# A change to a kernel

A Trainium2 kernel in raw Bass. Each change is traced through the code before it is run; then its result is given, and at the end why.

## The inputs

From the reference program:

~~~python
D_MODEL = 2048
BATCH = 1
SEQ = 256
DEPTH = 1
MIX_WIDTH = D_MODEL
ATTN_WIDTH = MIX_WIDTH // 2
CONV_WIDTH = MIX_WIDTH - ATTN_WIDTH
N_HEADS = 8
HEAD_DIM = ATTN_WIDTH // N_HEADS
QK_DIM = HEAD_DIM // 2
CONV_K = 3
D_FF = ((8 * D_MODEL + 3 * 256 - 1) // (3 * 256)) * 256
N_BUCKETS = 32
MAX_DISTANCE = 128
Q_BLOCK = 128
NORM_EPS = 1e-6
SUBLN_EPS = 1e-5
IN_COLS = 3 * ATTN_WIDTH + 3 * CONV_WIDTH
N_META = 16
HEAD_DIM_2 = 64
RWKV_HEADS = 16
RWKV_WIDTH = RWKV_HEADS * HEAD_DIM_2
FOX_HEADS = 16
FOX_WIDTH = FOX_HEADS * HEAD_DIM_2
DECAY_LORA = 96
AAA_LORA = 96
GATE_LORA = 256
D_FF_2 = -(-8 * D_MODEL // (3 * 256)) * 256
RMS_EPS = 1e-6
GN_EPS = 64e-5
ATTN_SCALE = HEAD_DIM_2 ** -0.5
RWKV_SPLITS = (RWKV_WIDTH, 2 * RWKV_WIDTH, 3 * RWKV_WIDTH,
               3 * RWKV_WIDTH + DECAY_LORA, 3 * RWKV_WIDTH + DECAY_LORA + AAA_LORA)
RWKV_COLS = 3 * RWKV_WIDTH + DECAY_LORA + AAA_LORA + GATE_LORA
FOX_SPLITS = (FOX_WIDTH, 2 * FOX_WIDTH, 3 * FOX_WIDTH)
def setup_inputs(seed=0):
    out = dict(first_inputs(seed))
    for name, value in second_inputs(seed + 1).items():
        if name != "x":
            out[name + "_2"] = value
    return out
def setup_inputs(seed=0):
    import zlib
    import numpy as np
    out = dict(_drawn_inputs(seed))
    spreads = {}
    factors = {'lambda_q1': 3.548,
     'lambda_q2': 56.63,
     'norm1_g_2': 2.999,
     'rwkv_w2_2': 8.0,
     'rwkv_a0_2': 7.363,
     'rwkv_k_k_2': 64.0,
     'rwkv_k_a_2': 5.288,
     'rwkv_gn_w_2': 30.381,
     'rwkv_gn_b_2': 64.0,
     'fox_q_norm_g_2': 8.0,
     'fox_k_norm_g_2': 8.0,
     'norm2_g_2': 8.0}
    for name, (base, spread) in spreads.items():
        noise = np.random.default_rng([zlib.crc32(name.encode()), seed]).standard_normal(out[name].shape)
        drawn = base * np.exp(spread * noise) if base else spread * noise
        out[name] = __import__('jax').numpy.asarray(drawn.astype(out[name].dtype))
    for name, factor in factors.items():
        out[name] = (out[name] * factor).astype(out[name].dtype)
    return out
~~~

## The kernel

This version passes the check below. Parts that the changes do not touch are left out, as marked.

~~~python
import math
from contextlib import ExitStack
import numpy as np
import concourse.bass as bass
from concourse import mybir
P = 128
D = 2048
SEQ = 256
META = 16
TOK = META + SEQ
KT = D // P
FF = 5632
# ... lines 13 to 20 left out
LANES = 16
RHD = 64
LORA = 96
RWKV_COLS = 3 * 1024 + 2 * LORA + 256
FOX0 = RWKV_COLS
GATE0 = RWKV_COLS + 3 * 1024 + LANES
UNIT_K = 4
UNIT_C = 512
# ... lines 29 to 35 stand in the diff
SUBLN_EPS = 1e-5
GN_EPS = 64e-5
F32 = mybir.dt.float32
F32R = mybir.dt.float32r
# ... lines 40 to 42 left out
def constants():
    p = np.arange(P)
    parts = {}
    parts["ident"] = np.eye(P)
# ... lines 47 to 55 left out
    def sums(n):
        s, t = np.arange(n)[:, None], np.arange(n)[None, :]
        mid = (s <= n // 2 - 1).astype(float)
        incl, excl = (s <= t) - mid, (s < t) - mid
        aux = np.concatenate([mid, 1 - mid, np.ones((n, 1))], axis=1)
        m = np.concatenate([incl, excl, aux], axis=1) * DECAY_SCALE
        return np.concatenate([m, np.zeros((P - n, m.shape[1]))], axis=0)
    parts["sums"] = sums(P)
# ... lines 64 to 70 stand in the diff
    sel[:, 7] = 1
    parts["tile_to_row"] = sel
    parts["causal_tokens"] = s <= t
    dist = 255 - np.arange(SEQ + P - 1)
    n = np.maximum(dist, 0)
    exact = BUCKETS // 2
    nf = np.maximum(n, exact).astype(np.float32)
    large = exact + (np.log(nf / np.float32(exact)) / np.float32(math.log(MAX_DIST / exact))
                     * np.float32(BUCKETS - exact)).astype(np.int32)
    bucket = np.where(n < exact, n, np.minimum(large, BUCKETS - 1))
    hot = np.zeros((P, dist.size))
# ... lines 82 to 84 left out
    at, out = {}, []
    n = 0
    for name, a in parts.items():
        at[name] = (n, n + a.shape[1])
        out.append(a.astype(np.float32))
        n += a.shape[1]
    return np.concatenate(out, axis=1), at
class Order:
    def __init__(self, sem, steps):
        self.sem, self.steps, self.next = sem, {s: n + 1 for n, s in enumerate(steps)}, 0
        assert len(self.steps) == len(steps)
    def did(self, step):
        self.next += 1
        assert self.steps[step] == self.next, (step, self.steps[step], self.next)
        return self.sem, 1
    def after(self, step):
        return self.sem, self.steps[step]
# ... lines 102 to 110 left out
def transformer_pair_kernel(nc, a, out, table_at):
    ctx = ExitStack()
    with ctx:
        sb = lambda name, shape, dt=F32: ctx.enter_context(nc.sbuf_tensor(name, shape, dt))
        sem = lambda name: ctx.enter_context(nc.semaphore(name))
# ... lines 116 to 122 left out
        tab = sb("tab", [P, n_tab])
        T = {n: tab[:, b:e] for n, (b, e) in table_at.items() if e <= n_tab}
        vec = sb("vec", [P, 2, P])
        rstd = sb("rstd", [P, TOK])
        inv = sb("inv", [P, TOK])
        ones = sb("ones", [P, P])
        lam = sb("lam", [P, 8])
        lam_in = sb("lam_in", [P, 4, QK])
        small = sb("small", [P, 64])
        small2 = sb("small2", [RHD, 2, TOK])
        half_a0 = sb("half_a0", [P, 8])
        f_bias = sb("f_bias", [P, 1])
        arena = sb("arena", [P, ARENA])
        psum = ctx.enter_context(nc.psum_tensor("psum", [P, 8, 512], F32))
# ... lines 137 to 145 left out
        ident = T["ident"]
# ... lines 147 to 151 left out
        def vb(col):
            return vec[:, 1, col:col + 1]
        X = slice(META, TOK)
# ... lines 155 to 163 left out
        def rows(w, col):
# ... lines 165 to 263 left out
        def unit_mm(lin, i, s, tiles, k0, tok, start, stop, first_of_bank=None):
# ... lines 265 to 267 left out
            for m, (dst, c, wd, place) in enumerate(tiles):
                if start and place is not None and place >= 0:
                    wait(pe, acc_free, lin.t0 + lin.tiles * i + place - 3)
                for k in range(UNIT_K):
# ... lines 272 to 276 left out
                    mm = pe.matmul(dst, w0, x1, start=False, stop=stop and k == UNIT_K - 1,
                                   skip_group_check=True)
# ... lines 279 to 369 left out
        def side_mm(lin, u, q, tok):
# ... lines 371 to 377 left out
            for k in (2 * q, 2 * q + 1):
                pe.matmul(dst, hi[:, k], act_hi[:, k, tok], start=k == 0, stop=False,
                          skip_group_check=True)
                pe.matmul(dst, hi[:, k], act_lo[:, k, tok], start=False, stop=False,
                          skip_group_check=True)
                mm = pe.matmul(dst, lo[:, k], act_hi[:, k, tok], start=False, stop=k == KT - 1,
                               skip_group_check=True)
# ... lines 385 to 529 left out
        sum_sq = sb("sum_sq", [P, TOK])
# ... lines 531 to 563 left out
        ACT_BASE, LO_BASE, at, at_lo = {}, {}, 0, 0
# ... lines 565 to 635 left out
        class Post(GroupNorm):
# ... lines 637 to 645 left out
            def by_gain(self, g):
                for k in range(4 * g, 4 * g + 4):
                    ins = nc.scalar.activation(f_gain[:, k], f_out[:, k], ACT.Copy, scale=self.gain(k))
# ... lines 649 to 675 left out
            def add(self, g):
# ... lines 677 to 684 left out
            def hi(self, g):
# ... lines 686 to 689 left out
                if g > 0:
# ... lines 691 to 693 left out
                    for m in range(4):
                        ins = s.activation(by_gain[g % 3][:, m, 0:n], res[:, 4 * g + m, self.tok], ACT.Copy,
                                           scale=self.gain_next(4 * g + m))
                    ins.then_inc(post_by, 1)
            def lo(self, g):
                v = nc.vector
                if g == 0:
                    for k in range(4):
                        v.wait_ge(act_hi_ready, ACT_BASE[self.nxt] + k + 1)
                        ins = v.scalar_tensor_tensor(out=act_lo[:, k, self.tok], in0=res[:, k, self.tok],
# ... lines 704 to 706 left out
                else:
# ... lines 708 to 710 left out
                    ins = v.tensor_tensor(act_lo[:, c, self.tok], by_gain[g % 3][:, :, 0:n],
# ... lines 712 to 937 left out
        mx, sums, rs = small[:, 0:8], small[:, 8:16], small[:, 16:24]
# ... lines 939 to 941 left out
        def mixer_pe(side):
# ... lines 943 to 952 left out
            for i in range(H + 1):
# ... lines 954 to 967 left out
                if i > 0:
# ... lines 969 to 982 left out
                    pe.matmul(o[:, 0:SEQ], v_tok[:, 0, hc], ws[:, 0:SEQ], start=True, stop=False,
                              skip_group_check=True)
# ... lines 985 to 1215 left out
        PIECES = [slice(0, META), slice(META, META + P), slice(META + P, TOK)]
# ... lines 1217 to 1224 left out
        ZP = TOK + 1
# ... lines 1226 to 1232 left out
        PAIR = 32 + META
        mh = [slice(32 * h, 32 * h + META) for h in range(2)]
        w2s, a2s, g2s = place(2, P), place(2, P), place(2, 2 * P)
        sg, gm = place(2, SEQ), place(4, 4 * P)
# ... lines 1237 to 1239 left out
        ar = place(2, TOK)
        einv, bh, kh = place(TOK), place(TOK), place(TOK)
        ld = place(3, P)
        toks = place(4, P)
        tokm = place(3, RHD)
# ... lines 1245 to 1247 left out
        state, state_h = place(RHD), place(RHD)
        xs, us = (diff[:, 1, n * P:(n + 1) * P].rearrange("p (h v) -> p h v", h=2) for n in range(2))
# ... lines 1250 to 1298 left out
        rd, ra, rp = (Order(sem(n), s) for n, s in (("rwkv_dve", rw_dve_steps), ("rwkv_act", rw_act_steps),
                                                    ("rwkv_pe", rw_pe_steps)))
        fox_dram = nc.dram_tensor("fox_rows", [24, P, TOK], F32, kind="Internal").ap()
        spilled = [sem(f"spilled{n}") for n in range(4)]
        fox_loaded = sem("fox_loaded")
# ... lines 1304 to 1346 left out
        flk = small2[:, 0]
# ... lines 1348 to 1359 left out
        def rwkv_pe(side):
# ... lines 1361 to 1370 left out
            def front(j):
# ... lines 1372 to 1377 left out
                for n, t in enumerate(PIECES):
                    rows = t.stop - t.start
# ... lines 1380 to 1391 left out
            for j in range(8):
                side(3)
                pe.wait_ge(*rd.after(("ld", j)))
                for n, t in enumerate(PIECES):
                    rows = t.stop - t.start
# ... lines 1397 to 1412 left out
                hs = [slice(h * RHD, (h + 1) * RHD) for h in range(2)]
# ... lines 1414 to 1417 left out
                mm.then_inc(*rp.did(("toks", j)))
                side(2)
                pe.wait_ge(*rd.after(("bv", j)))
                pe.wait_ge(*ra.after(("toks", j)))
# ... lines 1422 to 1479 left out
                pe.matmul(psum[0:PAIR, 0, 0:RHD], gm0[0:PAIR, 1], tokm[0:PAIR, 2], start=True, stop=True) \
                    .then_inc(*rp.did(("x0", j)))
                side(1)
                pe.wait_ge(*rd.after(("x0", j)))
                pe.matmul(psum[0:PAIR, 1, 0:RHD], inv_m[0][0:PAIR], xs[0:PAIR, 0], start=True, stop=True) \
                    .then_inc(*rp.did(("u0", j)))
# ... lines 1486 to 1494 stand in the diff
                    t = PIECES[c + 1]
# ... lines 1496 to 1504 stand in the diff
                    for h in range(2):
                        mm = pe.matmul(psum[:, 3, hs[h]], inv_s[0][:, 2 * h + c, :], xs[:, h],
                                       start=True, stop=True)
# ... lines 1508 to 1523 stand in the diff
                if j < 7:
                    front(j + 1)
                side(1)
                pe.wait_ge(*rd.after(("ys", j)))
                pe.matmul(psum[:, 3, 0:SEQ], T["head_center"], ys, start=True, stop=True) \
# ... lines 1529 to 1531 left out
            for j in range(8):
                mm = pe.matmul(psum[0:LANES, 0, 0:SEQ], T["half_to_row"][:, 14 - 2 * j:30 - 2 * j],
# ... lines 1534 to 1537 left out
            for j in range(8):
                b = j % 2
                pe.wait_ge(loaded_g2[b], 16 * (j // 2 + 1))
                if j >= 2:
                    pe.wait_ge(*rd.after(("y3", j - 2)))
# ... lines 1543 to 1555 left out
        def rwkv_act(side):
            s = nc.scalar
            def scaled(q):
                n = Z_ORDER[q]
                rows = rows_of(n)
# ... lines 1561 to 1572 left out
            s.activation(sg, z[:, 26:28, 1 + META:ZP], ACT.Sigmoid).then_inc(*ra.did("sigm"))
# ... lines 1574 to 1584 left out
            for j in range(8):
# ... lines 1586 to 1599 left out
                s.wait_ge(*PEA("toks"))
                s.activation(toks.rearrange("p a b -> p (a b)"), psum[:, 1, :], ACT.Copy)
                for h in range(2):
                    ins = s.activation(tokm[mh[h]].rearrange("p a b -> p (a b)"),
                                       psum[mh[h], 2, 0:3 * RHD], ACT.Copy)
                ins.then_inc(*ra.did(("toks", j)))
                side(6)
                def step(name, h, n, bank, wait_for=None, meta=True):
                    if wait_for:
                        s.wait_ge(*PEA((wait_for, h)))
                    ins = s.activation(inv_s[n][:, 2 * h:2 * h + 2],
                                       psum[:, 4 * h + bank, 0:2 * P].rearrange("p (q t) -> p q t", q=2),
                                       ACT.Copy)
                    if meta and h:
                        ins = s.activation(inv_m[n][0:PAIR], ps(bank, 1, True), ACT.Copy)
                    ins.then_inc(*ra.did(((name, h), j)))
# ... lines 1616 to 1622 left out
                    for h in heads:
                        step(f"p{m}", h, 3, 0, f"p{m}", m == 16)
                for h in heads:
                    s.wait_ge(*PEA(("p128", h)))
# ... lines 1627 to 1633 stand in the diff
                s.wait_ge(spilled[n], 16 * 6)
            for n in range(3):
                s.dma_start(fox_all[:, 8 * n:8 * n + 8],
                            fox_dram[8 * n:8 * n + 8].rearrange("t p c -> p t c")) \
# ... lines 1638 to 1642 left out
        def rwkv_dve(side):
            v = nc.vector
            def lerp(q):
                n = Z_ORDER[q]
                rows = rows_of(n)
                v.wait_ge(*ra.after(("zm", n)))
                v.scalar_tensor_tensor(out=z[0:rows, n, 1:ZP], in0=z[0:rows, n, 1:ZP],
                                       scalar=om[0:rows, n:n + 1], in1=shifts[q % 3][0:rows],
                                       op0=ALU.mult, op1=ALU.add).then_inc(*rd.did(("z", n)))
# ... lines 1652 to 1655 left out
            v.memset(gm, 0.0).then_inc(*rd.did("gm_zero"))
# ... lines 1657 to 1671 left out
            for j in range(8):
                R_, K_, V_ = zt(j), zt(8 + j), zt(16 + j)
                D_ = lambda n: rd.did((n, j))
# ... lines 1675 to 1677 left out
                v.tensor_scalar(ld[:, 1:3], ld[:, 1:3], 0.5, 0.5, ALU.mult, ALU.add).then_inc(*D_("ld"))
                side(3)
                v.wait_ge(*ra.after(("a", j)))
                v.tensor_scalar(a_t, a_t, 0.5, 0.5, ALU.mult, ALU.add).then_inc(*D_("a"))
                v.wait_ge(*A_("a"))
                v.tensor_scalar(kf, a_t, 1.0, vb(V_KA + j), ALU.subtract, ALU.mult).then_inc(*D_("t1"))
                v.wait_ge(*A_("t1"))
                v.scalar_tensor_tensor(out=kf, in0=kf, scalar=1.0, in1=K_, op0=ALU.add, op1=ALU.mult) \
                    .then_inc(*D_("kf"))
                v.wait_ge(*rp.after(("kkspread", j)))
                v.scalar_tensor_tensor(out=kkn, in0=K_, scalar=vb(V_KK + j), in1=psum[:, 2, 0:TOK],
                                       op0=ALU.mult, op1=ALU.mult).then_inc(*D_("kkn"))
                v.wait_ge(*A_("kf"))
                v.scalar_tensor_tensor(out=diff[:, 0], in0=R_, scalar=vb(V_RK + j), in1=kf,
                                       op0=ALU.mult, op1=ALU.mult).then_inc(*D_("rk"))
                side(2)
                v.wait_ge(*A_("kkn"))
                v.tensor_tensor(bh, kkn, a_t, ALU.mult).then_inc(*D_("b"))
                v.wait_ge(*A_("b"))
                v.wait_ge(*ra.after(("exp", j)))
                v.tensor_tensor(bh, bh, einv, ALU.mult).then_inc(*D_("bh"))
                v.tensor_tensor(kh, kf, einv, ALU.mult).then_inc(*D_("kh"))
                v.scalar_tensor_tensor(out=ar[:, 0], in0=kkn, scalar=-1.0, in1=ar[:, 0], op0=ALU.mult,
                                       op1=ALU.mult).then_inc(*D_("ah"))
                v.tensor_tensor(ar[:, 1], R_, ar[:, 1], ALU.mult).then_inc(*D_("rh"))
# ... lines 1703 to 1719 left out
                for h in heads:
                    ins = v.tensor_tensor(gm0[mh[h], :, mh[h]],
# ... lines 1722 to 1734 left out
                def step(name, h, f, wait_for=None, meta=True):
                    if wait_for:
                        v.wait_ge(*wait_for)
                    for args in both_sizes(h, meta):
                        ins = f(*args)
# ... lines 1740 to 1781 left out
                for h in heads:
                    v.wait_ge(*PEA(("d128", h)))
                    v.tensor_copy(inv_s[0][0:64, 2 * h:2 * h + 2, 64:P],
                                  psum[0:64, 4 * h + 1, 0:2 * P].rearrange("p (q t) -> p q t", q=2)[:, :, 0:64]) \
                        .then_inc(*D_(("r128", h)))
                side(1)
                v.wait_ge(*PEA("x0"))
                v.tensor_copy(xs[0:PAIR, 0], psum[0:PAIR, 0, 0:RHD]) \
                    .then_inc(*D_("x0"))
                side(1)
                v.wait_ge(*PEA("u0"))
                v.tensor_copy(us[0:PAIR, 0], psum[0:PAIR, 1, 0:RHD]) \
                    .then_inc(*D_("u0"))
                side(1)
                v.wait_ge(*PEA("s0"))
                v.tensor_scalar(state, psum[:, 2, 0:RHD], eaux[:, 1:2], None, ALU.mult) \
                    .then_inc(*D_("s0"))
                v.wait_ge(*A_("s0"))
                v.tensor_scalar(state_h, state, eaux[:, 3:4], None, ALU.mult).then_inc(*D_("sh1"))
                side(2)
                for c in (1, 2):
                    v.wait_ge(*PEA(f"x{c}"))
                    v.tensor_copy(xs, psum[:, 0:2, 0:RHD]).then_inc(*D_(f"x{c}"))
                    side(1)
                    v.wait_ge(*PEA(f"u{c}"))
                    v.tensor_copy(us, psum[:, 3, 0:P].rearrange("p (h v) -> p h v", h=2)) \
                        .then_inc(*D_(f"u{c}"))
                    side(1)
                    if c == 1:
                        v.tensor_scalar(state, state, eaux[:, 5:6], None, ALU.mult).then_inc(*D_("sd"))
                        v.wait_ge(*PEA("y1s1"))
                        v.wait_ge(*A_("sd"))
                        v.scalar_tensor_tensor(out=state, in0=psum[:, 2, 0:RHD], scalar=eaux[:, 4:5],
                                               in1=state, op0=ALU.mult, op1=ALU.add) \
                            .then_inc(*D_("s1"))
                        v.wait_ge(*A_("s1"))
                        v.tensor_scalar(state_h, state, eaux[:, 6:7], None, ALU.mult) \
                            .then_inc(*D_("sh2"))
                        side(2)
                v.wait_ge(*PEA("y2"))
                v.tensor_copy(ys.rearrange("p (c t) -> p c t", c=2), psum[:, 4:6, 0:P]) \
                    .then_inc(*D_("ys"))
# ... lines 1824 to 1829 stand in the diff
            v.tensor_scalar(rows_y, psum[0:LANES, 0, 0:SEQ], 1.0 / RHD, GN_EPS, ALU.mult, ALU.add) \
                .then_inc(*rd.did("yvar"))
            v.wait_ge(*rd.after("yvar"))
            v.reciprocal(rows_y, rows_y).then_inc(*rd.did("yinv"))
            side(8)
            for j in range(8):
                yj = zt(j)[:, META:TOK]
                v.wait_ge(*rp.after(("out", j)))
                v.scalar_tensor_tensor(out=yj, in0=yj, scalar=vb(V_GNW + j), in1=psum[:, 2 + j % 2, 0:SEQ],
                                       op0=ALU.mult, op1=ALU.mult).then_inc(*rd.did(("y1", j)))
                v.wait_ge(*rd.after(("y1", j)))
                v.scalar_tensor_tensor(out=yj, in0=yj, scalar=vb(V_GNB + j), in1=zt(16 + j)[:, META:TOK],
                                       op0=ALU.add, op1=ALU.add).then_inc(*rd.did(("y2", j)))
                v.wait_ge(*rd.after(("y2", j)))
                v.tensor_tensor(yj, psum[:, 4 + j % 2, 0:SEQ], yj, ALU.mult).then_inc(*rd.did(("y3", j)))
# ... lines 1845 to 1847 left out
        fq, fk, fv = (fox_all[:, 8 * n:8 * n + 8] for n in range(3))
        V_ROWS = 16 * ZP
        fsq = [area(28 * ZP, 8, TOK), area(V_ROWS, 8, TOK)]
        at0 = V_ROWS
        fs_s = [place(2, META + P + TOK) for _ in range(2)]
        fwm = place(2, SEQ)
        assert at0 <= 24 * ZP
        at0 = after_gm + 6 * SEQ
        vtm, lft, c_tok = place(P), place(3, LANES), place(2, LANES)
        fmx_s, fsum_s, frs_s = (small[:, c:c + 8].rearrange("p (a b) -> p a b", a=2)
                                for c in (32, 40, 48))
# ... lines 1859 to 1902 stand in the diff
            v.tensor_scalar(c_neg[0:LANES], psum[0:LANES, 2, 0:TOK], -1.0, None, ALU.mult) \
                .then_inc(*fd.did("cneg"))
# ... lines 1905 to 1914 stand in the diff
            for j in range(9):
# ... lines 1916 to 1926 stand in the diff
                    v.wait_ge(*fa.after(("exp", j - 1)))
                    v.reciprocal(frs, fsum).then_inc(*fd.did(("rs", j - 1)))
                    v.wait_ge(*fd.after(("rs", j - 1)))
                    for h in range(2):
                        for b, part in enumerate((fs[:, h, 0:N1], fs[:, h, N1:])):
                            ins = v.tensor_scalar(part, part, frs[:, 2 * h + b:2 * h + b + 1], None,
                                                  ALU.mult)
                    ins.then_inc(*fd.did(("w", j - 1)))
# ... lines 1935 to 1939 left out
                v.wait_ge(*fp.after(("scores", j)))
                if j >= 2:
                    v.wait_ge(*fp.after(("wt", j - 2)))
                for h in range(2):
                    v.scalar_tensor_tensor(out=fs[:, h, 0:N1], in0=psum[:, 4 + h, 0:N1],
                                           scalar=c_tok[:, 0, 2 * j + h:2 * j + h + 1],
                                           in1=T["fox_mask"][:, P:TOK], op0=ALU.add, op1=ALU.add) \
                        .then_inc(*D_(f"s1{h}"))
                    v.scalar_tensor_tensor(out=fs[:, h, N1:], in0=psum[:, 4 + h, N1:N1 + N2],
                                           scalar=c_tok[:, 1, 2 * j + h:2 * j + h + 1],
                                           in1=T["fox_mask"], op0=ALU.add, op1=ALU.add) \
                        .then_inc(*D_(f"s2{h}"))
                v.wait_ge(*fd.after(("s21", j)))
                v.tensor_reduce(fmx[:, 0::2], fs[:, :, 0:N1], AX, ALU.max).then_inc(*D_("max1"))
                v.tensor_reduce(fmx[:, 1::2], fs[:, :, N1:], AX, ALU.max).then_inc(*D_("max2"))
                v.wait_ge(*fd.after(("max2", j)))
                v.tensor_scalar(fmx, fmx, -1.0, None, ALU.mult).then_inc(*D_("neg"))
# ... lines 1957 to 1968 stand in the diff
            side(16)
            s.wait_ge(*fd.after("qkinv"))
            s.activation(rows_qk, rows_qk, ACT.Sqrt).then_inc(*fa.did("qkr"))
            for j in range(9):
                if j < 8:
                    side(4)
                if j > 0:
                    s.wait_ge(*fp.after(("v", j - 1)))
                    s.activation(vt.rearrange("p a b -> p (a b)"), psum[:, 2, 0:2 * P], ACT.Copy)
                    s.activation(vtm[0:META], psum[0:META, 2, 2 * P:3 * P], ACT.Copy) \
                        .then_inc(*fa.did(("v", j - 1)))
                    side(3 if j == 8 else 8)
                    s.wait_ge(*fp.after(("wt", j - 1)))
                    s.activation(fwt, psum[:, 0:2, 0:384], ACT.Copy)
                    s.activation(fwm[0:META], psum[0:META, 3, :].rearrange("p (h t) -> p h t", h=2),
                                 ACT.Copy).then_inc(*fa.did(("wt", j - 1)))
                    side(3)
                    s.wait_ge(*fp.after(("o", j - 1)))
                    s.activation(fq[:, j - 1, X], psum[:, 2, 0:SEQ], ACT.Copy) \
                        .then_inc(*fa.did(("o", j - 1)))
                    side(3)
                else:
                    side(5)
                if j < 8:
                    fs, fmx, fsum = fs_s[j % 2], fmx_s[:, j % 2], fsum_s[:, j % 2]
                    s.wait_ge(*fd.after(("neg", j)))
                    for h in range(2):
                        for b, part in enumerate((fs[:, h, 0:N1], fs[:, h, N1:])):
                            n = 2 * h + b
                            ins = s.activation(part, part, ACT.Exp, bias=fmx[:, n:n + 1],
                                               accum_out=fsum[:, n:n + 1])
                    ins.then_inc(*fa.did(("exp", j)))
        def fox_pe(side):
            pe = nc.tensor
# ... lines 2003 to 2009 stand in the diff
            pe.wait_ge(*fd.after("lft"))
            tri = T["gram_mask"][:, P:2 * P]
            for n, t in enumerate(PIECES):
                for b in range(n + 1):
                    rows = PIECES[b].stop - PIECES[b].start
                    rhs = tri[0:rows, 0:t.stop - t.start] if b == n else ones[0:rows, 0:t.stop - t.start]
                    mm = pe.matmul(psum[0:LANES, 2, t], lft[0:rows, b, :], rhs, start=b == 0, stop=b == n)
                    if n:
                        mm = pe.matmul(psum[:, 3, (n - 1) * LANES:n * LANES], rhs, lft[0:rows, b, :],
                                       start=b == 0, stop=b == n)
# ... lines 2020 to 2040 stand in the diff
                    if j > 1:
                        pe.wait_ge(*fa.after(("o", j - 2)))
                    for n in (1, 2):
                        pe.transpose(psum[:, 2, (n - 1) * P:n * P], fv[:, j - 1, PIECES[n]], ident)
                    pe.transpose(psum[0:META, 2, 2 * P:3 * P], fv[:, j - 1, PIECES[0]], ident) \
# ... lines 2046 to 2059 stand in the diff
                    continue
                fs = fs_s[(j - 1) % 2]
                pe.wait_ge(*fd.after(("w", j - 1)))
                for h in range(2):
                    w1, w2 = fs[:, h, 0:N1], fs[:, h, N1:]
                    pe.transpose(psum[:, h, 0:P], w1[:, META:N1], ident)
                    pe.transpose(psum[:, h, P:2 * P], w2[:, META:N1], ident)
                    pe.transpose(psum[:, h, 2 * P:3 * P], w2[:, N1:TOK], ident)
                    pe.transpose(psum[0:META, 3, 2 * h * P:(2 * h + 1) * P], w1[:, 0:META], ident)
                    mm = pe.transpose(psum[0:META, 3, (2 * h + 1) * P:(2 * h + 2) * P], w2[:, 0:META],
                                      ident)
# ... lines 2071 to 2085 stand in the diff
        gate_parts = [z[:, 8:16, 0:SEQ], area(after_gm, 6, SEQ), area(24 * ZP, 4, SEQ),
                      area(28 * ZP, 14, SEQ)]
        gate_tiles = [part[:, n:n + 1] for part in gate_parts for n in range(part.shape[1])]
        assert len(gate_tiles) == 32 and 28 * ZP + 14 * SEQ <= after_gm
# ... lines 2090 to 2092 left out
        def y_src(k):
            return zt(k)[:, META:TOK] if k < 8 else fq[:, k - 8, X]
        def gates_evac(t):
# ... lines 2096 to 2099 left out
            if t == 18:
                v.wait_ge(*fp.after("qksum"))
            v.tensor_tensor(gate_tiles[t], psum[:, SIDE_BANK + t % 2:SIDE_BANK + t % 2 + 1, 0:SEQ],
                            rstd[:, X].unsqueeze(1), ALU.mult).then_inc(acc_free, 1)
        def gates_sigmoid():
            nc.scalar.wait_ge(acc_free, L["gates"].t1)
            for n, part in enumerate(gate_parts):
                ins = nc.scalar.activation(part, part, ACT.Sigmoid)
            ins.then_inc(gates_done, 1)
        def branch_evac(i, g):
# ... lines 2110 to 2117 left out
            if g == 1:
                v.wait_ge(acc_free, lin.t0 + 8 * i + 8)
                part = merged[:, 4 * i:4 * i + 4]
                v.tensor_tensor(part, part, gated, ALU.add).then_inc(merged_done, 1)
        def add_evac(i, g):
            lin, v = L["w_o"], nc.vector
            for m in range(4):
                wait_tile(lin, i, g, m)
                t = res[:, bass.ds(4 * i + m, 1), X]
                v.tensor_tensor(t, psum[:, m:m + 1, 0:SEQ], t, ALU.add).then_inc(acc_free, 1)
# ... lines 2128 to 2355 left out
            end_copy(3, 1)
        @block.gpsimd
        def _(pool):
# ... lines 2359 to 2364 stand in the diff
        "norm_mix_post", "norm_ffn_pre", "norm_ffn_post", "meta_tokens_2", "norm1_g_2", "w_in_2",
        "rwkv_mu_2", "rwkv_w0_2", "rwkv_w2_2", "rwkv_a0_2", "rwkv_a2_2", "rwkv_g2_2", "rwkv_k_k_2",
        "rwkv_k_a_2", "rwkv_r_k_2", "rwkv_gn_w_2", "rwkv_gn_b_2", "fox_q_norm_g_2", "fox_k_norm_g_2",
# ... lines 2368 to 2384 left out
~~~

## The check

Each version is built for the chip and then run in the instruction-level simulator with its race detector on. The run must end, and the outputs must be finite and agree with the reference within bounds. A version can fail by a data race, a semaphore race, a deadlock, NaN or inf, wrong values, a read of memory that it has not written, or a refusal by the build. The simulator fills memory that was never written with NaN and refuses most reads of bytes that still belong to an earlier tile. The race detector takes semaphore waits and drains, with what follows from them, as order. Queue order serves between TensorE's matmuls and transposes, except in the row-tile case below; on another engine it does not order a compute instruction's write after an earlier compute instruction's read, whatever the distance. It also counts as data races, when nothing orders them, two engines on one PSUM bank and 32-partition quadrant, reads included; two matmuls from different row tiles of one tiling mode into one bank and quadrant; and two Pool instructions in which different Q7 cores both read or both write the same 16 partitions, the cores being counted from each operand's start partition. A wait on an engine's compute instruction covers its earlier compute instructions. Most reads of SBUF or PSUM bytes last written under another tensor's name are refused, padding included.

## Change 1, to the kernel above

~~~diff
--- before.py
+++ after.py
@@ -29,7 +29,7 @@
 SIDE_BANK = 6
 RAW = 4
 LAMBDA_INIT = 0.2
-ARENA = 19520
+ARENA = 19504
 MASKED = -1e30
 DECAY_SCALE = -math.exp(-0.5)
 RMS_EPS = 1e-6
@@ -64,7 +64,7 @@
     parts["sums_meta"] = sums(META)
     k = np.arange(TOK)[None, :]
     parts["fox_mask"] = np.where(k <= P + META + p[:, None], 0.0, MASKED)
-    sel = np.zeros((P, 30))
+    sel = np.zeros((P, 46))
     sel[:64, 14], sel[64:, 15] = 1, 1
     parts["half_to_row"] = sel
     sel = np.zeros((P, 15))
@@ -1486,9 +1486,10 @@
                 side(1)
                 pe.wait_ge(*rd.after(("u0", j)))
                 for h in range(2):
-                    o = psum[hs[h], 2, 0:RHD]
-                    pe.matmul(o, tokm[mh[h], 0], us[mh[h], 0], start=True, stop=False)
-                    mm = pe.matmul(o, tokm[mh[h], 1], tokm[mh[h], 2], start=False, stop=True)
+                    pe.matmul(psum[hs[h], 2, 0:RHD], tokm[mh[h], 0], us[mh[h], 0], start=True, stop=False)
+                for h in range(2):
+                    mm = pe.matmul(psum[hs[h], 2, 0:RHD], tokm[mh[h], 1], tokm[mh[h], 2],
+                                   start=False, stop=True)
                 mm.then_inc(*rp.did(("s0", j)))
                 side(2)
                 for c in range(2):
@@ -1496,9 +1497,11 @@
                     vtok = toks[:, 2 + c]
                     pe.wait_ge(*rd.after((f"sh{c + 1}", j)))
                     for h in range(2):
-                        o = psum[:, h, 0:RHD]
-                        pe.matmul(o, gm[:, 2 * h + c, 2 * P:3 * P], vtok[:, hs[h]], start=True, stop=False)
-                        mm = pe.matmul(o, ar[hs[h], 0, t], state_h[hs[h], :], start=False, stop=True)
+                        pe.matmul(psum[:, h, 0:RHD], gm[:, 2 * h + c, 2 * P:3 * P], vtok[:, hs[h]],
+                                  start=True, stop=False)
+                    for h in range(2):
+                        mm = pe.matmul(psum[:, h, 0:RHD], ar[hs[h], 0, t], state_h[hs[h], :],
+                                       start=False, stop=True)
                     mm.then_inc(*rp.did((f"x{c + 1}", j)))
                     side(1)
                     pe.wait_ge(*rd.after((f"x{c + 1}", j)))
@@ -1508,16 +1511,21 @@
                     mm.then_inc(*rp.did((f"u{c + 1}", j)))
                     side(1)
                     pe.wait_ge(*rd.after((f"u{c + 1}", j)))
+                    y = [psum[hs[h], 4 + c, 0:P] for h in range(2)]
                     for h in range(2):
-                        o = psum[hs[h], 4 + c, 0:P]
-                        pe.matmul(o, us[:, h], gm[:, 2 * h + c, P:2 * P], start=True, stop=False)
-                        pe.matmul(o, vtok[:, hs[h]], gm[:, 2 * h + c, 3 * P:4 * P], start=False, stop=False)
-                        mm = pe.matmul(o, state_h[hs[h], :], ar[hs[h], 1, t], start=False, stop=True)
+                        pe.matmul(y[h], us[:, h], gm[:, 2 * h + c, P:2 * P], start=True, stop=False)
+                    for h in range(2):
+                        pe.matmul(y[h], vtok[:, hs[h]], gm[:, 2 * h + c, 3 * P:4 * P],
+                                  start=False, stop=False)
+                    for h in range(2):
+                        mm = pe.matmul(y[h], state_h[hs[h], :], ar[hs[h], 1, t], start=False, stop=True)
                     if c == 0:
                         for h in range(2):
-                            o = psum[hs[h], 2, 0:RHD]
-                            pe.matmul(o, toks[:, 0, hs[h]], us[:, h], start=True, stop=False)
-                            mm = pe.matmul(o, toks[:, 1, hs[h]], vtok[:, hs[h]], start=False, stop=True)
+                            pe.matmul(psum[hs[h], 2, 0:RHD], toks[:, 0, hs[h]], us[:, h],
+                                      start=True, stop=False)
+                        for h in range(2):
+                            mm = pe.matmul(psum[hs[h], 2, 0:RHD], toks[:, 1, hs[h]], vtok[:, hs[h]],
+                                           start=False, stop=True)
                     mm.then_inc(*rp.did(("y1s1" if c == 0 else "y2", j)))
                     if c == 0:
                         side(2)
@@ -1627,7 +1635,10 @@
                     s.activation(inv_s[3][64:P, 2 * h:2 * h + 2, 0:64],
                                  psum[64:P, 4 * h, 0:2 * P].rearrange("p (q t) -> p q t", q=2)[:, :, 0:64],
                                  ACT.Copy).then_inc(*ra.did((("p128", h), j)))
-                side(13)
+                side(4)
+                if j == 5:
+                    fox_act_f()
+                side(9)
             s.wait_ge(*rd.after(("yc", 7)))
             s.activation(y_sq, z[:, 0:8, 1 + META:ZP], ACT.Square).then_inc(*ra.did("ysq"))
             for n in range(4):
@@ -1824,6 +1835,8 @@
                 side(1)
                 v.wait_ge(*PEA("yc"))
                 v.tensor_copy(zt(j)[:, META:TOK], psum[:, 3, 0:SEQ]).then_inc(*D_("yc"))
+                if j in (4, 6):
+                    fox_dve_abs() if j == 4 else fox_dve_log()
             side(8)
             v.wait_ge(*rp.after("ysum"))
             rows_y = rows_kk[:, 0:SEQ]
@@ -1859,44 +1872,53 @@
         assert at0 <= FOX_AT
         scan_tab = tab[:, table_at["upper8"][0]:table_at["sums_meta"][1]]
         fwt = scan_tab[:, 0:768].rearrange("p (h t) -> p h t", h=2)
-        kn = scan_tab[:, 768:768 + TOK]
-        fl2, fl3 = scan_tab[:, 0:TOK], scan_tab[:, TOK:2 * TOK]
-        qn, c_neg = inv[:, 0:SEQ], sum_sq
+        fl2, c_neg = small2[:, 1], small2[:, 1]
+        C_ROW = (RHD, 0)
+        qn = [inv[:, 0:SEQ], tab[:, table_at["head_sum"][0]:table_at["head_center"][1]]]
+        kn = [scan_tab[:, 768:768 + TOK], sum_sq]
+        c_rows = sem("c_rows")
         vt = lam_in[:, :, :].rearrange("p a b -> p (a b)").rearrange("p (a b) -> p a b", a=2)
         N1, N2 = META + P, TOK
         fr = slice(32, 32 + LANES)
-        fd_steps = ["f1", "f2", "fmin", "fabs", "flog", "lft", "cneg", "ctok", "qkvar", "qkinv", "gq"]
+        fd_steps = ["f1", "f2", "fmin", "fabs", "flog", "lft", "cneg", "ctok", "qkvar", "qkinv",
+                    "zeros", "ones", "gq"]
         fa_steps = ["fexp", "fln", "qsq", "ksq", "qkr"]
         fp_steps = ["lft", "ctok", "qksum"]
         for j in range(9):
-            fd_steps += [(n, j) for n in ("qn", "kn") if j < 8] + [(n, j - 1) for n in ("rs", "w") if j]
+            fd_steps += [(n, j) for n in ("qn0", "qn1", "kn0", "kn1") if j < 8] + [(n, j - 1) for n in ("rs", "w") if j]
             fd_steps += [(n, j) for n in ("s10", "s20", "s11", "s21", "max1", "max2", "neg") if j < 8]
             fa_steps += [(n, j - 1) for n in ("v", "wt", "o") if j] + [("exp", j)] * (j < 8)
             fp_steps += [("spread", j)] * (j < 8) + [("v", j - 1)] * (j > 0) + [("scores", j)] * (j < 8)
             fp_steps += [(n, j - 1) for n in ("wt", "o") if j]
         fd, fa, fp = (Order(sem(n), s) for n, s in (("fox_dve", fd_steps), ("fox_act", fa_steps),
                                                     ("fox_pe", fp_steps)))
-        rows_qk = small2[0:LANES]
+        rows_qk = small2[0:32 + LANES, 0]
+        qk_rows = (slice(0, LANES), slice(32, 32 + LANES))
         def fox_dve_f():
             v = nc.vector
             v.tensor_tensor(flk[fr], psum[fr, 4, 0:TOK], rstd[fr, :], ALU.mult).then_inc(*fd.did("f1"))
             v.wait_ge(fox_bias_loaded, 16)
             v.wait_ge(*fd.after("f1"))
             v.tensor_scalar(flk[fr], flk[fr], f_bias[fr, 0:1], None, ALU.add).then_inc(*fd.did("f2"))
+        def fox_dve_abs():
+            v = nc.vector
+            v.wait_ge(*fd.after("f2"))
+            v.tensor_scalar(fl2[fr], flk[fr], 0.0, None, ALU.min).then_inc(*fd.did("fmin"))
+            v.wait_ge(*fd.after("fmin"))
+            v.scalar_tensor_tensor(out=fl2[fr], in0=fl2[fr], scalar=-2.0, in1=flk[fr], op0=ALU.mult,
+                                   op1=ALU.add).then_inc(*fd.did("fabs"))
+        def fox_dve_log():
+            v = nc.vector
+            v.wait_ge(*fa.after("fln"))
+            v.scalar_tensor_tensor(out=flk[fr], in0=flk[fr], scalar=0.0, in1=fl2[fr], op0=ALU.min,
+                                   op1=ALU.subtract).then_inc(*fd.did("flog"))
         def fox_dve(side):
             v = nc.vector
             for n in range(4):
                 v.wait_ge(spilled[n], 16 * 6)
-            v.wait_ge(*fd.after("f2"))
-            v.tensor_scalar(fl3[fr], flk[fr], 0.0, None, ALU.min).then_inc(*fd.did("fmin"))
-            v.wait_ge(*fd.after("fmin"))
-            v.scalar_tensor_tensor(out=fl2[fr], in0=fl3[fr], scalar=-2.0, in1=flk[fr], op0=ALU.mult,
-                                   op1=ALU.add).then_inc(*fd.did("fabs"))
-            v.wait_ge(*fa.after("fln"))
-            v.tensor_tensor(fl3[fr], fl3[fr], fl2[fr], ALU.subtract).then_inc(*fd.did("flog"))
             v.wait_ge(*fp.after("lft"))
-            v.tensor_copy(lft[0:META, 0:1], psum[0:META, 5, 0:LANES].unsqueeze(1))
-            v.tensor_copy(lft[:, 1:3], psum[:, 5, LANES:3 * LANES].rearrange("p (a b) -> p a b", a=2)) \
+            v.tensor_copy(lft[0:META, 0:1], psum[0:META, 1, 0:LANES].unsqueeze(1))
+            v.tensor_copy(lft[:, 1:3], psum[:, 1, LANES:3 * LANES].rearrange("p (a b) -> p a b", a=2)) \
                 .then_inc(*fd.did("lft"))
             side(8)
             v.wait_ge(*fp.after("ctok"))
@@ -1905,10 +1927,16 @@
             v.tensor_copy(c_tok, psum[:, 3, 0:2 * LANES].rearrange("p (a b) -> p a b", a=2)) \
                 .then_inc(*fd.did("ctok"))
             v.wait_ge(*fp.after("qksum"))
-            v.tensor_scalar(rows_qk, psum[0:LANES, 0:2, 0:TOK], 1.0 / RHD, RMS_EPS, ALU.mult, ALU.add) \
+            v.tensor_scalar(rows_qk, psum[0:32 + LANES, 0, 0:TOK], 1.0 / RHD, RMS_EPS, ALU.mult, ALU.add) \
                 .then_inc(*fd.did("qkvar"))
             v.wait_ge(*fd.after("qkvar"))
             v.reciprocal(rows_qk, rows_qk).then_inc(*fd.did("qkinv"))
+            for t, h in ((qn[0], 1), (kn[0], 1), (qn[1], 0), (kn[1], 0)):
+                ins = v.memset(t[h * RHD:(h + 1) * RHD], 0.0)
+            ins.then_inc(*fd.did("zeros"))
+            v.wait_ge(*fd.after("zeros"))
+            v.memset(qn[0][C_ROW[0]:C_ROW[0] + 1], 1.0)
+            v.memset(qn[1][C_ROW[1]:C_ROW[1] + 1], 1.0).then_inc(*fd.did("ones"))
             v.tensor_scalar(lam[:, 6:7], vb(G_FQ), RHD ** -0.5, None, ALU.mult).then_inc(*fd.did("gq"))
             v.wait_ge(*fd.after("gq"))
             side(8)
@@ -1916,11 +1944,15 @@
                 D_ = lambda n: fd.did((n, j))
                 if j < 8:
                     v.wait_ge(*fp.after(("spread", j)))
-                    v.scalar_tensor_tensor(out=qn, in0=fq[:, j, X], scalar=lam[:, 6:7],
-                                           in1=psum[:, 0, X], op0=ALU.mult, op1=ALU.mult) \
-                        .then_inc(*D_("qn"))
-                    v.scalar_tensor_tensor(out=kn, in0=fk[:, j], scalar=vb(G_FK), in1=psum[:, 1, 0:TOK],
-                                           op0=ALU.mult, op1=ALU.mult).then_inc(*D_("kn"))
+                    hs = [slice(h * RHD, (h + 1) * RHD) for h in range(2)]
+                    for h, r in enumerate(hs):
+                        v.scalar_tensor_tensor(out=qn[h][r], in0=fq[r, j, X], scalar=lam[r, 6:7],
+                                               in1=psum[r, 0, X], op0=ALU.mult, op1=ALU.mult) \
+                            .then_inc(*D_(f"qn{h}"))
+                    for h, r in enumerate(hs):
+                        v.scalar_tensor_tensor(out=kn[h][r], in0=fk[r, j], scalar=vb(G_FK)[r],
+                                               in1=psum[r, 1, 0:TOK], op0=ALU.mult, op1=ALU.mult) \
+                            .then_inc(*D_(f"kn{h}"))
                     side(4)
                 if j > 0:
                     fs, fsum, frs = (t[(j - 1) % 2] for t in (fs_s, per(fsum_s), per(frs_s)))
@@ -1957,12 +1989,24 @@
                 side(5 if j == 0 else 11)
         def per(t):
             return [t[:, 0], t[:, 1]]
-        def fox_act(side):
+        def fox_pool():
+            g = nc.gpsimd
+            g.wait_ge(*fd.after("ones"))
+            for j in range(8):
+                if j:
+                    g.wait_ge(*fp.after(("scores", j - 1)))
+                for h in range(2):
+                    n = 2 * j + h
+                    g.dma_start(kn[h][C_ROW[h]:C_ROW[h] + 1, 0:TOK], c_neg[n:n + 1]).then_inc(c_rows, 16)
+        def fox_act_f():
             s = nc.scalar
             s.wait_ge(*fd.after("fabs"))
             s.activation(fl2[fr], fl2[fr], ACT.Exp, scale=-1.0).then_inc(*fa.did("fexp"))
             s.wait_ge(*fa.after("fexp"))
             s.activation(fl2[fr], fl2[fr], ACT.Ln, bias=1.0).then_inc(*fa.did("fln"))
+        def fox_act(side):
+            s = nc.scalar
+            s.wait_ge(*rd.after(("y3", 7)))
             s.wait_ge(fox_loaded, 48)
             s.activation(fsq[0], fq, ACT.Square).then_inc(*fa.did("qsq"))
             s.activation(fsq[1], fk, ACT.Square).then_inc(*fa.did("ksq"))
@@ -2003,7 +2047,7 @@
             pe.wait_ge(*fd.after("flog"))
             for n, t in enumerate(PIECES):
                 rows = t.stop - t.start
-                mm = pe.transpose(psum[0:rows, 5, n * LANES:(n + 1) * LANES], fl3[fr, t],
+                mm = pe.transpose(psum[0:rows, 1, n * LANES:(n + 1) * LANES], flk[fr, t],
                                   ident[fr, 32:32 + LANES])
             mm.then_inc(*fp.did("lft"))
             side(4)
@@ -2020,21 +2064,23 @@
             mm.then_inc(*fp.did("ctok"))
             side(4)
             pe.wait_ge(*fa.after("ksq"))
-            for n in range(2):
-                for j in range(8):
-                    mm = pe.matmul(psum[0:LANES, n, 0:TOK], T["half_to_row"][:, 14 - 2 * j:30 - 2 * j],
-                                   fsq[n][:, j], start=j == 0, stop=j == 7)
+            for j in range(8):
+                for n, rows in enumerate((slice(0, 32), qk_rows[1])):
+                    at = 14 - 2 * j
+                    mm = pe.matmul(psum[rows, 0, 0:TOK],
+                                   T["half_to_row"][:, at:at + rows.stop - rows.start],
+                                   fsq[n][:, j], start=j == 0, stop=j == 7, skip_group_check=True)
             mm.then_inc(*fp.did("qksum"))
             side(8)
             pe.wait_ge(*fa.after("qkr"))
             for j in range(9):
                 if j < 8:
-                    for n in range(2):
+                    for n, rows in enumerate(qk_rows):
                         for h in range(2):
+                            lane = rows.start + 2 * j + h
                             mm = pe.matmul(psum[h * RHD:(h + 1) * RHD, n, 0:TOK],
-                                           ident[0:LANES, 2 * j + h:2 * j + h + 1]
-                                           .broadcast_to([LANES, RHD]),
-                                           small2[0:LANES, n], start=True, stop=True)
+                                           ident[rows, lane:lane + 1].broadcast_to([LANES, RHD]),
+                                           rows_qk[rows], start=True, stop=True)
                     mm.then_inc(*fp.did(("spread", j)))
                     side(4)
                 if j > 0:
@@ -2046,14 +2092,12 @@
                         .then_inc(*fp.did(("v", j - 1)))
                     side(3)
                 if j < 8:
-                    pe.wait_ge(*fd.after(("kn", j)))
+                    pe.wait_ge(*fd.after(("kn1", j)))
+                    pe.wait_ge(c_rows, 32 * (j + 1))
                     for h in range(2):
-                        r = slice(h * RHD, (h + 1) * RHD)
-                        head = ident[0:LANES, 2 * j + h:2 * j + h + 1].broadcast_to([LANES, P])
                         for c, (o, n) in enumerate(((0, N1), (N1, N2))):
-                            out_ = psum[:, 4 + h, o:o + n]
-                            pe.matmul(out_, qn[r, c * P:(c + 1) * P], kn[r, 0:n], start=True, stop=False)
-                            mm = pe.matmul(out_, head, c_neg[0:LANES, 0:n], start=False, stop=True)
+                            mm = pe.matmul(psum[:, 4 + h, o:o + n], qn[h][:, c * P:(c + 1) * P],
+                                           kn[h][:, 0:n], start=True, stop=True)
                     mm.then_inc(*fp.did(("scores", j)))
                     side(5)
                 if j == 0:
@@ -2071,15 +2115,16 @@
                 mm.then_inc(*fp.did(("wt", j - 1)))
                 side(3)
                 pe.wait_ge(*fa.after(("wt", j - 1)))
-                for h in range(2):
-                    r = slice(h * RHD, (h + 1) * RHD)
-                    o = psum[r, 2, :]
-                    pe.matmul(o[:, 0:SEQ], vtm[0:META, r], fwm[0:META, h], start=True, stop=False,
+                hs = [slice(h * RHD, (h + 1) * RHD) for h in range(2)]
+                for h, r in enumerate(hs):
+                    pe.matmul(psum[r, 2, 0:SEQ], vtm[0:META, r], fwm[0:META, h], start=True, stop=False,
                               skip_group_check=True)
-                    pe.matmul(o[:, 0:SEQ], vt[:, 0, r], fwt[:, h, 0:SEQ], start=False, stop=False,
+                for h, r in enumerate(hs):
+                    pe.matmul(psum[r, 2, 0:SEQ], vt[:, 0, r], fwt[:, h, 0:SEQ], start=False, stop=False,
                               skip_group_check=True)
-                    mm = pe.matmul(o[:, P:SEQ], vt[:, 1, r], fwt[:, h, 256:384], start=False, stop=True,
-                                   skip_group_check=True)
+                for h, r in enumerate(hs):
+                    mm = pe.matmul(psum[r, 2, P:SEQ], vt[:, 1, r], fwt[:, h, 256:384], start=False,
+                                   stop=True, skip_group_check=True)
                 mm.then_inc(*fp.did(("o", j - 1)))
                 side(3)
             side()
@@ -2359,6 +2404,7 @@
             rows_load(pool, 1)
             mixer_pool()
             rwkv_pool()
+            fox_pool()
 _TABLES, _AT = constants()
 _INS = ["x", "w_in", "w_out", "lambda_q1", "lambda_k1", "lambda_q2", "lambda_k2", "subln_gain",
         "conv_w", "conv_norm_gain", "rel_bias", "w_gate", "w_up", "w_down", "norm_mix_pre",
~~~

### Trace

1. Hunks in order.
 - ARENA loses 16 floats per partition and half_to_row gains 16 columns.
 - rwkv_pe: the s0, x, y and s1 matmuls are regrouped over h (banks 2, 0/1, 4+c, 2).
 - rwkv_act: side(13) becomes side(4), fox_act_f at j=5, side(9).
 - rwkv_dve: fox_dve_abs after j=4, fox_dve_log after j=6.
 - Fox buffers: fl2 and c_neg become small2[:,1], qn and kn become pairs, c_rows is new, steps zeros/ones/qn0/qn1/kn0/kn1 are new, and rows_qk becomes small2[0:48, 0].
 - fox_dve: lft is read from bank 1; memsets and per-head qn/kn are added.
 - fox_pool (DMA rows) is new; fox_act waits y3(7).
 - fox_pe: lft in bank 1, qksum in bank 0 only, spread from two row tiles, scores as one K=128 matmul, o regrouped.
 - The gpsimd block calls fox_pool.

2. Space. `np.zeros((P, 46))` adds 16·4 = 64 bytes to tab, provided half_to_row lies inside n_tab, and `ARENA = 19504` returns 64 bytes. The net growth is nil. `place` and FOX_AT definitions are left out; `assert at0 <= FOX_AT` is the printed guard, and the new layout places nothing more in the arena.

3. Slices of half_to_row. The first slice is at : at+32 with at = 14-2j: j=0 gives 14:46, j=3 gives 8:40, j=7 gives 0:32. All fit 46. Column 14 lands on output row 2j and column 15 on 2j+1, with zeros elsewhere. The old ysum slice 14-2j:30-2j is unchanged. The values agree.

4. s0 regrouping. Do interleaved starts clear each other? h=0 writes partitions 0:64 of bank 2 and h=1 writes 64:128. The Trainium skill's PSUM page bounds a first_mm clear to the bank and the quadrants written, so quadrants 0-1 and 2-3 are independent. The operands tokm[mh[h]] sit at partitions 0 and 32, hence different row tiles, but in different quadrants. No collision follows. Each accumulation stays in its own row tile.

5. x: the two full-height matmuls go to banks 0 and 1, then the K=64 ones to the same banks from row tiles 0 and 64. A full tile and a half tile are different tiling modes, and per bank the order is unchanged. y: bank 4+c, halves by partition, with starts on h=0 and h=1 in separate quadrants; the last pair uses row tile h into half h. s1 is K=128 throughout. The semaphore is on the final mm in each case, and matmuls complete in order.

6. Could a group check refuse two open groups in one bank? The groups occupy disjoint quadrants, so a check following the hardware rule accepts them. The check's own granularity is not printed. This remains a risk, not a finding.

7. fox_dve_abs. `v.wait_ge(*fd.after("f2"))`, then fl2 = min(f,0), a wait on fmin, then -2·min+f = |f|. flk held f up to fox_dve before, so partitions 32:48 of small2[:,0] were undisturbed. Is small2[32:48, 1] used by the rwkv loop? rows_kk's definition is left out; its printed use pairs with psum[0:LANES], which has 16 rows. Nothing printed touches 32:48.

8. fox_act_f at j=5 waits fabs (count 4), which DVE reaches at the end of j=4. That needs nothing from ACT j=5, so no cycle arises. fox_dve_log at the end of j=6 waits fln (count 2), which ACT issues at j=5. flog rewrites flk, which fabs had read: fabs → ACT → fln → flog orders the write. min(f,0) - ln(1+e^-|f|) is right. The fd counts f1, f2, fmin, fabs, flog match the list, if fox_dve_f precedes the loop; its source bank 4 is reused by the loop, which fits that.

9. fox_pe now may pass `fd.after("flog")` before y3(7). What does it write? Bank 1, partitions 0:128. The out matmuls and y1/y3 reads use banks 2+j%2 and 4+j%2, and ysum/yvar use bank 0. The last printed bank 1 reader is x2 (`psum[:, 0:2, 0:RHD]`), which PE waited for by rd x2. The next PE writes, banks 2 and 3, follow `pe.wait_ge(*fd.after("lft"))`, and that DVE copy comes after y3(7). Had the transposes stayed in bank 5, y3(7) would have collided; the bank move avoids it.

10. ACT lost the barrier that fabs used to provide. fsq[1] covers z rows from 16·ZP that y2 reads. `s.wait_ge(*rd.after(("y3", 7)))` restores it, and y3 itself waits behind out(7), which covers the PE reads.

11. qksum: n=0 writes partitions 0:32 and n=1 writes 32:48 of bank 0, different quadrants, both K=128. start at j=0 clears each alone. yvar's read of bank 0 is covered by ACT's y3(7) wait before ksq. DVE then reads psum[0:48]; rows 16:32 hold zeros from the 32-wide matmul, so every byte is written and the reciprocal sees eps. It overwrites flk rows 32:48 after waiting qksum, which covers the lft transposes.

12. Spread: n=0 takes ident[0:16, 2j+h] and n=1 takes ident[32:48, 32+2j+h] with small2[32:48, 0]; the diagonals match. Row tile 0 goes only to bank 0 and row tile 32 only to bank 1, so no bank and quadrant is shared. At j=0, bank 1's lft result was copied before DVE's lft increment. At j=4, earlier wt(2) transposes had been waited by `fa.after(("wt", j - 1))`, and DVE's reads of spread 3 by kn1.

13. New operands. Zeros: qn[0], kn[0] rows 64:128; qn[1], kn[1] rows 0:64. After zeros, row 64 of qn[0] and row 0 of qn[1] become 1. The data rows are the other halves. K=128 products therefore give head h plus 1·c_row. All 128 rows are written before scores(0). kn[0] is scan_tab 768:1040, formerly kn; kn[1] is sum_sq, formerly c_neg; qn[1] is head_sum..head_center. The last printed reader of the latter is yc(7), and qksum's wait covers all earlier PE reads. Its width is 256 if those two 128-wide tables are adjacent; their lines are left out.

14. c_neg is small2[0:16, 1], written at cneg; fl2 is rows 32:48, disjoint. fox_pool waits ones, which follows cneg and zeros in completion. Trip j=0: two DMAs, c_rows reaches 32, PE waits 32. j=3: Pool waits scores(2), c_rows reaches 128 = 32·4. j=7: 256. Can a later DMA fill an earlier count? No: trip j+1 is issued only after scores(j), which itself needed the full 32(j+1). The skill's sharing warning is met, since PE waits for both DMAs of a trip and nothing else is in flight.

15. kn data for trip j+1: DVE waits spread(j+1), issued after scores(j), so the PE reads have ended. Pool writes row 64 or 0 while DVE writes the other half; they are disjoint. Step order qn0, qn1, kn0, kn1 is emitted as listed. Operands at partition 64 for h=1 (fq, lam, vec, psum, output) share a quadrant.

16. o regrouping: bank 2, halves by partition; K=16 from row 0 for both, then K=128, with the h=0 group untouched by h=1's start. fox_pool stands last in the gpsimd block, so it delays nothing after it.

17. Weighing: no race, cycle or wrong value was found. The riskiest new access is the Pool DMA into kn, closed by `pe.wait_ge(c_rows, 32 * (j + 1))` and `g.wait_ge(*fp.after(("scores", j - 1)))`. What remains is the unseen group check of step 6 and unseen tenants of small2. The forecast is a pass.

Verdict before the run: it passes the check (chance of passing: 77 in 100).

### Result

The version passed the check. It also gave the right result on a Trainium2 chip.

## Why change 1 passed

A near version failed with a data race:

~~~text
RaceCondition: Single-core race (core 0)
WRITE(arena) without proper synchronization with prior op WRITE(arena) that updates g2_slices1 to 64, but this WRITE only waited on g2_slices1 >= 48. The prior op is SDMA packets on SWDGE queue 0 (qPoolDynamic) engines 0,1,2,3,4,5,6,7,8,9,10,11,12,13,14,15 (#81 on engine 0).
Prior Instruction I-21994 :  PL DMACopy wait:S[rwkv_pe]>=328 out=[dt.float32@arena_set+8412:[[19504, 128], [128, 2], [1, 128]]] in=[dt.float32@rwkv_g2_2_set+896:[[1024, 128], [131072, 2], [1, 128]]] queue=qPoolDynamic mode=Copy oob_is_err=True cce_op=AluOpType.bypass single_packet=False ant_dge_precooked=False  update:S[g2_slices1]+=16
[cut]
~~~

From that version to this one:

~~~diff
--- before.py
+++ after.py
@@ -1918,6 +1918,6 @@
                 v.wait_ge(spilled[n], 16 * 6)
             v.wait_ge(*fp.after("lft"))
-            v.tensor_copy(lft[0:META, 0:1], psum[0:META, 5, 0:LANES].unsqueeze(1))
-            v.tensor_copy(lft[:, 1:3], psum[:, 5, LANES:3 * LANES].rearrange("p (a b) -> p a b", a=2)) \
+            v.tensor_copy(lft[0:META, 0:1], psum[0:META, 1, 0:LANES].unsqueeze(1))
+            v.tensor_copy(lft[:, 1:3], psum[:, 1, LANES:3 * LANES].rearrange("p (a b) -> p a b", a=2)) \
                 .then_inc(*fd.did("lft"))
             side(8)
@@ -2007,4 +2007,5 @@
         def fox_act(side):
             s = nc.scalar
+            s.wait_ge(*rd.after(("y3", 7)))
             s.wait_ge(fox_loaded, 48)
             s.activation(fsq[0], fq, ACT.Square).then_inc(*fa.did("qsq"))
@@ -2047,5 +2048,5 @@
             for n, t in enumerate(PIECES):
                 rows = t.stop - t.start
-                mm = pe.transpose(psum[0:rows, 5, n * LANES:(n + 1) * LANES], flk[fr, t],
+                mm = pe.transpose(psum[0:rows, 1, n * LANES:(n + 1) * LANES], flk[fr, t],
                                   ident[fr, 32:32 + LANES])
             mm.then_inc(*fp.did("lft"))
~~~

The tight place is ACT's entry into the fox part. Before the change, `fox_act` began with `s.wait_ge(*fd.after("fabs"))`. The "fabs" step was issued by `fox_dve`, after the y3 loop. The change moves it into the j = 4 trip, so it no longer says anything about the last g2 loads. The line that replaces it is `s.wait_ge(*rd.after(("y3", 7)))`. DVE reached y3(7) only after `rp.after(("out", 7))`, and PE reached out(7) only after `loaded_g2[1]` >= 16·(7//2+1) = 64.

The near version lacks that wait. Its message names the Pool DMA that raises g2_slices1 to 64, at arena offset 8412, and a later arena write that knew only 48. The later writer is not named. It is likely the "qsq" activation: `fsq[0]` is `area(28 * ZP, 8, TOK)`, from 28·273 = 7644 to 7644 + 2176 = 9820, and 8412 lies inside.

The near version also put the lft transposes in bank 5, which y3(7) reads as `psum[:, 4 + j % 2, 0:SEQ]`. PE could pass "flog" before that read. No run shows this second conflict by itself. Bank 1 avoids it, as its last printed reader, x2(7), was already waited for.

The deciding rule is the check's: unordered writes to the same bytes race. The message shows it applied.

The trace in hindsight. Step 10 decided it: it saw that ACT had lost the barrier "fabs" gave and closed it with the y3(7) wait, through out(7). It named the z rows under `fsq[1]`; the near version's message points to the g2 bytes, likely under `fsq[0]`, and the same line covers both. Step 9 rightly found why bank 5 had to go. Step 17 ranked the Pool DMA as the riskiest access, though the near failure lay at step 10's wait.



Steps 2, 6, 7 and 13 rested on left-out lines: table placement, the group check, other users of `small2`, and the width of the second `qn`. The pass settles these for the build and the simulator, and the chip run gave the right result.

To carry over. When a step that another engine waits on is moved earlier, list every write behind that wait and check that reused bytes, including those filled by DMA, are still ordered through some other wait.
